# A change to a kernel

A Trainium2 kernel in Tile. Each change is traced through the code before it is run; then its result is given, and at the end why.

## The inputs

From the reference program:

~~~python
D_MODEL = 1024
BATCH = 1
SEQ = 1024
DEPTH = 1
SSM_HEADS = 16
SSM_HEAD_DIM = 64
SSM_WIDTH = SSM_HEADS * SSM_HEAD_DIM
SSM_GROUPS = 2
SSM_STATE = 128
CONV_WIDTH = 4
CHUNK = 128
CONV_DIM = SSM_WIDTH + 2 * SSM_GROUPS * SSM_STATE
ATT_HEADS = 16
ATT_HEAD_DIM = 64
ATT_WIDTH = ATT_HEADS * ATT_HEAD_DIM
Q_BLOCK = 128
MIX_WIDTH = SSM_WIDTH + ATT_WIDTH
D_FF = 4 * D_MODEL
SPLITS = [SSM_WIDTH,
          SSM_WIDTH + CONV_DIM,
          SSM_WIDTH + CONV_DIM + SSM_HEADS,
          SSM_WIDTH + CONV_DIM + SSM_HEADS + ATT_WIDTH,
          SSM_WIDTH + CONV_DIM + SSM_HEADS + 2 * ATT_WIDTH,
          SSM_WIDTH + CONV_DIM + SSM_HEADS + 3 * ATT_WIDTH]
IN_COLS = SPLITS[-1] + ATT_HEADS
DEEPNORM_ALPHA = (2.0 * DEPTH) ** 0.25
DEEPNORM_BETA = (8.0 * DEPTH) ** -0.25
LN_EPS = 1e-5
RMS_EPS = 1e-5
kernel_name = "hymba_ssd_fox_deepnorm_adaln"
_drawn_inputs = setup_inputs
def setup_inputs(seed: int = 0) -> dict:
    key = jax.random.key(seed)
    ks = jax.random.split(key, 24)
    f32 = jnp.float32
    nrm = lambda k, shape, s: jax.random.normal(k, shape, f32) * s
    dt0 = jnp.exp(jax.random.uniform(ks[6], (DEPTH, SSM_HEADS), f32,
                                     np.log(1e-3).astype(np.float32), np.log(1e-1).astype(np.float32)))
    return {
        "x": nrm(ks[0], (BATCH, SEQ, D_MODEL), 1.0),
        "c": nrm(ks[1], (BATCH, D_MODEL), 1.0),
        "w_ada": nrm(ks[2], (DEPTH, D_MODEL, 6 * D_MODEL), 0.5 * D_MODEL ** -0.5),
        "b_ada": nrm(ks[3], (DEPTH, 6 * D_MODEL), 0.01),
        "w_in": nrm(ks[4], (DEPTH, D_MODEL, IN_COLS), D_MODEL ** -0.5),
        "conv_w": nrm(ks[5], (DEPTH, CONV_WIDTH, CONV_DIM), CONV_WIDTH ** -0.5),
        "conv_b": nrm(ks[7], (DEPTH, CONV_DIM), 0.01),
        "dt_bias": dt0 + jnp.log(-jnp.expm1(-dt0)),
        "a_log": jnp.log(jax.random.uniform(ks[8], (DEPTH, SSM_HEADS), f32, 1.0, 16.0)),
        "d_skip": 1.0 + nrm(ks[9], (DEPTH, SSM_HEADS), 0.1),
        "ssm_norm_w": 1.0 + nrm(ks[10], (DEPTH, SSM_WIDTH), 0.05),
        "f_bias": jax.random.uniform(ks[11], (DEPTH, ATT_HEADS), f32, 1.0, 4.0),
        "attn_norm_w": 1.0 + nrm(ks[12], (DEPTH, ATT_WIDTH), 0.05),
        "w_out": nrm(ks[13], (DEPTH, MIX_WIDTH, D_MODEL), DEEPNORM_BETA * MIX_WIDTH ** -0.5),
        "ln1_g": 1.0 + nrm(ks[14], (DEPTH, D_MODEL), 0.05),
        "ln1_b": nrm(ks[15], (DEPTH, D_MODEL), 0.01),
        "w_ff_in": nrm(ks[16], (DEPTH, D_MODEL, D_FF), D_MODEL ** -0.5),
        "w_ff_out": nrm(ks[17], (DEPTH, D_FF, D_MODEL), DEEPNORM_BETA * D_FF ** -0.5),
        "ln2_g": 1.0 + nrm(ks[18], (DEPTH, D_MODEL), 0.05),
        "ln2_b": nrm(ks[19], (DEPTH, D_MODEL), 0.01),
    }
def setup_inputs(seed=0):
    import zlib
    import numpy as np
    out = dict(_drawn_inputs(seed))
    spreads = {}
    factors = {'b_ada': 3.593,
     'conv_b': 8.0,
     'ssm_norm_w': 3.402,
     'attn_norm_w': 3.369,
     'ln1_b': 5.587,
     'ln2_b': 5.694}
    for name, (base, spread) in spreads.items():
        noise = np.random.default_rng([zlib.crc32(name.encode()), seed]).standard_normal(out[name].shape)
        drawn = base * np.exp(spread * noise) if base else spread * noise
        out[name] = __import__('jax').numpy.asarray(drawn.astype(out[name].dtype))
    for name, factor in factors.items():
        out[name] = (out[name] * factor).astype(out[name].dtype)
    return out
~~~

## The kernel

This version passes the check below. Parts that the changes do not touch are left out, as marked.

~~~python
from contextlib import ExitStack, contextmanager
import concourse.bass as bass
import concourse.tile as tile
from concourse import mybir
from concourse.masks import make_identity
from concourse._compat import with_exitstack
F32 = mybir.dt.float32
F32R = mybir.dt.float32r
BF16 = mybir.dt.bfloat16
AF = mybir.ActivationFunctionType
ALU = mybir.AluOpType
PSUM = bass.MemoryType.PSUM
DRAM = bass.MemoryType.DRAM
P = 128
D = 1024
T = 1024
KT = D // P
TB = T // P
NH = 16
NPAIR = 8
NF = 32
ALPHA = 2.0 ** 0.25
LN_EPS = 1e-5
RMS_EPS = 1e-5
NEG = -1.0e30
TAPS = None
@with_exitstack
def layer_kernel(ctx, tc, x, xT, cols, rows3, w_ada, b_ada, w_in, w_dtf, w_out, ln_rows, w1, w2, out):
    nc = tc.nc
    def tap(name, t):
        if TAPS is not None and name in TAPS:
            shape = list(t.shape)
            o = nc.dram_tensor(f"tap_{name}", shape, F32, kind="ExternalOutput").ap()
            nc.sync.dma_start(out=o, in_=t)
    cst = ctx.enter_context(tc.tile_pool(name="cst", bufs=1))
    sb = ctx.enter_context(tc.tile_pool(name="sb", bufs=1))
    sm = ctx.enter_context(tc.tile_pool(name="sm", bufs=4))
    ps = ctx.enter_context(tc.tile_pool(name="ps", bufs=1, space=PSUM))
    dr = ctx.enter_context(tc.tile_pool(name="dr", bufs=1, space=DRAM))
    SLOTS = {"hx": 8, "qk": 8, "v": 4, "w": 3, "raw": 2, "P": 5, "pt": 4, "cum": 2, "misc": 3}
    def T4(tag, name, dt=F32, shape=(P, 1024)):
        return sb.tile(list(shape), dt, name=name, tag=tag, bufs=SLOTS[tag])
    def R4(tag, name, shape=(P, 1024)):
        return T4(tag, name, F32R, shape)
    PB = {"mm": 1, "S": 2, "t": 2, "o": 1}
    def PT(tag, name, shape=(P, 512), dt=F32):
        return ps.tile(list(shape), dt, name=name, tag=tag, bufs=PB[tag])
    def mm(o, l, r, start, stop):
        nc.tensor.matmul(o, l, r, start=start, stop=stop)
    def load(o, i):
        return nc.sync.dma_start(out=o, in_=i)
    store = load
    @contextmanager
    def after(ins):
        with tc.issue_after(ins.ins):
            yield
    def split(raw, hi, lo, hi_eng="pool", scale=None, lo_eng="dve"):
        if scale is None:
            if hi_eng == "pool":
                nc.gpsimd.tensor_scalar(hi, raw, 1.0, 1.0, op0=ALU.mult, op1=ALU.mult)
            elif hi_eng == "act":
                nc.scalar.copy(hi, raw)
            else:
                nc.vector.tensor_copy(hi, raw)
            eng = nc.vector if lo_eng == "dve" else nc.gpsimd
            eng.tensor_tensor(lo, raw, hi.bitcast(F32), op=ALU.subtract)
        else:
            nc.scalar.activation(hi, raw, AF.Copy, scale=scale)
            nc.vector.scalar_tensor_tensor(lo, raw, scale, hi.bitcast(F32), op0=ALU.mult, op1=ALU.subtract)
    identf = cst.tile([P, P], F32, name="identf")
    make_identity(nc, identf)
    identb = cst.tile([P, P], BF16, name="identb")
    nc.vector.tensor_copy(identb, identf)
    ones = cst.tile([P, P], F32, name="ones")
    nc.vector.memset(ones, 1.0)
    tri = cst.tile([P, P], F32, name="tri")
    nc.gpsimd.affine_select(tri, ones, pattern=[[1, P]], compare_op=ALU.is_ge, fill=0.0, base=0,
                            channel_multiplier=-1)
    maskf = cst.tile([P, P], F32, name="maskf")
    nc.vector.memset(maskf, 0.0)
    nc.gpsimd.affine_select(maskf, maskf, pattern=[[-1, P]], compare_op=ALU.is_ge, fill=NEG, base=0,
                            channel_multiplier=1)
    maskb = cst.tile([P, P], BF16, name="maskb")
    nc.vector.tensor_copy(maskb, maskf)
    mhalf = cst.tile([P, 8], F32, name="mhalf")
    nc.vector.memset(mhalf, -0.5)
    sgn = cst.tile([P, 32], F32, name="sgn")
    nc.vector.memset(sgn[:, :16], 1.0)
    nc.vector.memset(sgn[:, 16:], -1.0)
    col = cst.tile([P, 156], F32, name="col")
    load(col, cols)
    b_t = col[:, 8:56]
    cw = col[:, 56:104].rearrange("p (a b) -> p a b", b=4)
# ... lines 94 to 97 left out
    c_act = cst.tile([P, KT], F32, name="c_act")
    nc.scalar.activation(c_act, col[:, 0:8], AF.Silu)
    SH1, SC1, G1, SH2, SC2, G2 = range(6)
    mod_t = cst.tile([P, 6, KT], F32, name="mod_t")
    def ada_sum(sec, j, tag, name):
        raw = T4(tag, "raw_ada", shape=(P, KT, P))
        load(raw, w_ada[sec * 8 + j])
        nc.gpsimd.tensor_tensor(raw, raw, c_act.unsqueeze(2).broadcast_to([P, KT, P]), op=ALU.mult)
        red = sb.tile([P, P], F32, name="ada_red", tag="q2", bufs=4)
        nc.vector.tensor_reduce(red, raw.rearrange("p k c -> p c k"), axis=mybir.AxisListType.X, op=ALU.add)
        return red
    hT = []
    marks = {}
    ADA_TAGS = ["P"] * 5 + ["pt"] * 4 + ["cum"] * 2 + ["P"] * 5
    HI_DVE = 5
    PE_ADA = 2
    def h_tile(j):
        pst = PT("t", "ada_ps", (P, 2))
        for i, sec in enumerate((SC1, SH1)):
            if j < PE_ADA:
                raw = T4(ADA_TAGS[2 * j + i], "raw_ada", shape=(P, KT, P))
                load(raw, w_ada[sec * 8 + j])
                for k in range(KT):
                    mm(pst[:, i:i + 1], raw[:, k, :], c_act[:, k:k + 1], k == 0, k == KT - 1)
            else:
                mm(pst[:, i:i + 1], ada_sum(sec, j, ADA_TAGS[2 * j + i], "r"), ones[:, 0:1], True, True)
        nc.vector.scalar_tensor_tensor(mod_t[:, SC1, j:j + 1], pst[:, 0:1], 1.0, b_t[:, 8 + j:9 + j],
                                       op0=ALU.add, op1=ALU.add)
        nc.vector.tensor_tensor(mod_t[:, SH1, j:j + 1], pst[:, 1:2], b_t[:, j:j + 1], op=ALU.add)
        xt = T4("v", "xt")
        marks["xt"] = load(xt, xT[j * P:(j + 1) * P, :])
        nc.scalar.activation(xt, xt, AF.Identity, scale=mod_t[:, SC1, j:j + 1], bias=mod_t[:, SH1, j:j + 1])
        t = sb.tile([P, 2, T], F32R, name="h_hl", tag="hx", bufs=SLOTS["hx"])
        split(xt, t[:, 0, :], t[:, 1, :], "dve" if j >= HI_DVE else "act")
        hT.append((t[:, 0, :], t[:, 1, :]))
    g_rows = {}
    gsum = {}
    def ada_rest(sec, j):
        red = ada_sum(sec, j, "raw", "r")
        yield
        pst = PT("mm", "adar_ps", (P, P))
        if sec in (G1, G2):
            mm(pst, ones, red, True, True)
            if j == 0:
                gsum[sec] = dr.tile([P, 1024], F32, name=f"grow{sec}")
            g = sb.tile([P, P], F32, name="ada_g", tag="q2", bufs=4)
            nc.vector.tensor_copy(g, pst)
            load(gsum[sec][:, j * P:(j + 1) * P], g)
        else:
            mm(pst[:, 0:1], red, ones[:, 0:1], True, True)
# ... lines 148 to 150 left out
    def ada_some(n):
        for g in pend:
            next(g, None)
        pend.clear()
        for _ in range(min(n, len(rest))):
            g = ada_rest(*rest.pop(0))
            next(g)
            pend.append(g)
    def w_prep(src, hi_eng="pool", tag="w"):
        raw = T4("raw", "raw_w", shape=(P, KT, P))
        ld = load(raw, src)
        w = []
        for kh in range(2):
            t = R4(tag, "w_hl", (P, 2, 4, P))
            split(raw[:, kh * 4:kh * 4 + 4, :], t[:, 0], t[:, 1], hi_eng)
            w.append(t)
        return w, ld
    def wk_(w, k):
        return w[k // 4][:, 0, k % 4, :], w[k // 4][:, 1, k % 4, :]
    def proj(w, half, M=P, o=None, tag="mm", ks=range(KT)):
        if o is None:
            o = PT(tag, "mm_ps")
        ts = slice(half * 512, half * 512 + 512)
        for k in ks:
            whi, wlo = wk_(w, k)
            mm(o[:M], whi, hT[k][0][:, ts], k == 0, False)
            mm(o[:M], whi, hT[k][1][:, ts], False, False)
            mm(o[:M], wlo, hT[k][0][:, ts], False, k == KT - 1)
        return o
# ... lines 180 to 184 left out
    ZI, XI, QI, KI, VI = 0, 8, 20, 28, 36
# ... lines 186 to 188 left out
    row3 = cst.tile([P, 48], F32, name="row3")
# ... lines 190 to 193 left out
    for half in range(2):
# ... lines 195 to 199 left out
    dtn = cst.tile([P, 8, 32], F32, name="dtn")
# ... lines 201 to 217 left out
    an = cst.tile([P, 16], F32, name="an")
    nc.scalar.activation(an, alog, AF.Exp)
    al = cst.tile([P, 8, 32], F32, name="al")
# ... lines 221 to 227 left out
    cs = cst.tile([P, 8, 32], F32, name="cs")
    tot = cst.tile([P, 8, 32], F32, name="tot")
    nc.vector.tensor_copy(tot, ttp)
    nc.vector.tensor_copy(cs, csp)
    dte = cst.tile([P, 8, 16], F32, name="dte")
    nc.vector.tensor_tensor(dte, tot[:, :, :16], cs[:, :, :16], op=ALU.subtract)
    nc.scalar.activation(dte, dte, AF.Exp)
    etot = cst.tile([P, 8, 16], F32, name="etot")
    nc.scalar.activation(etot, tot[:, :, :16], AF.Exp)
    rowd = dr.tile([32, T], F32, name="rowd")
    def row_form(first):
        rows = T4("misc", "rows")
        for hb in range(2):
            rp = PT("t", "r_ps")
            for b in range(4):
                nc.tensor.transpose(rp[:16, b * P:(b + 1) * P], cs[:, hb * 4 + b, first:first + 16], identf)
            nc.vector.tensor_copy(rows[:16, hb * 512:hb * 512 + 512], rp[:16])
        load(rowd[first:first + 16, :], rows[:16])
    row_form(0)
    def forget_rows():
        off = cst.tile([P, 8, 16], F32, name="off")
        nc.vector.tensor_copy(off[:, 0, :], tot[:, 0, 16:])
        for b in range(1, 7):
            nc.vector.tensor_tensor(off[:, b, :], off[:, b - 1, :], tot[:, b, 16:], op=ALU.add)
        nc.vector.tensor_tensor(cs[:, 1:, 16:], cs[:, 1:, 16:], off[:, 0:7, :], op=ALU.add)
        row_form(16)
# ... lines 254 to 262 left out
        for half in range(2):
# ... lines 264 to 273 left out
    def z_tile(i):
        w, _ = w_prep(w_in[ZI + i])
        z = T4("qk", "z_s")
        for half in range(2):
            o = proj(w, half, tag="t")
            nc.scalar.activation(z[:, half * 512:half * 512 + 512], o, AF.Silu)
        return z
    persist = ["P", "P", "P", "P", "P", "pt"]
    CT, BN, CBM = [], [], []
    def group_prep(g):
        wb = w_first[0] if g == 0 else None
        bT = conv_tile(8 + g, "qk", "qk", wb, PT("S", "b_ps", (P, 1024)) if g == 0 else None)
        cT = conv_tile(10 + g, "qk", persist[3 * g], None, PT("S", "c_ps", (P, 1024)) if g == 0 else None)
        bn = T4(persist[3 * g + 1], "b_nat", shape=(P, 8, P))
# ... lines 288 to 299 left out
    yd = dr.tile([16, P, T], F32, name="yd")
# ... lines 301 to 346 left out
    FR_AT = 0
# ... lines 348 to 350 left out
    xz = [(conv_tile(0, "qk", "qk", w_x), z_tile(0))]
    for p in range(NPAIR - 1):
        wn = w_prep(w_in[XI + p + 1])[0]
        ssd(p, *xz[p])
        xz.append((conv_tile(p + 1, "qk", "qk", wn), z_tile(p + 1)))
# ... lines 356 to 360 left out
    def qkv(p, st):
        ws = [w_prep(w_in[QI + p])]
        yield
        for n, idx, scale in (("q", KI + p, 0.125), ("k", VI + p, 1.0), ("v", None, None)):
# ... lines 365 to 372 left out
            for half in range(2):
# ... lines 374 to 378 left out
                if idx is not None:
                    e = sm.tile([P, 512], F32, name="qk_e", tag="o_half", bufs=2)
# ... lines 381 to 390 left out
        for half in range(2):
# ... lines 392 to 400 left out
    def probs(st, h, g, cum):
# ... lines 402 to 404 left out
        for i in range(2):
            tb = 2 * g + i
            W = (tb + 1) * P
# ... lines 408 to 423 left out
            m = sm.tile([P, 4], F32, name="m", tag="m", bufs=6)
# ... lines 425 to 432 left out
    def swap(st, h, g):
        q1 = st["q"][h]
        t0 = 2 * g * P
        q2 = sb.tile([P, 256], F32R, name="q2", tag="q2", bufs=4)
        store(q2[0:64, :].bitcast(F32), q1[64:128, t0:t0 + 256].bitcast(F32))
        store(q2[64:128, :].bitcast(F32), q1[0:64, t0:t0 + 256].bitcast(F32))
        st.setdefault("q2", {})[h, g] = q2
    def weigh(st, h, g, pts, og):
        for cc in range(g + 1):
            last = cc == g
# ... lines 443 to 459 left out
    def finish(p, g, o, yT):
        gs = slice(g * 256, g * 256 + 256)
        for h in range(2):
            mine = slice(h * 64, h * 64 + 64)
            other = slice(64 - h * 64, 128 - h * 64)
            ot = sm.tile([P, 256], F32, name="o_half", tag="o_2", bufs=2)
            nc.scalar.copy(ot[mine, :], o[other, h, :])
            nc.vector.tensor_tensor(yT[mine, gs], o[mine, h, :], ot[mine, :], op=ALU.add)
        if g == 3:
# ... lines 469 to 471 left out
            if p == NPAIR - 1:
                marks["last"] = ld
    def mod_row(sec, tag, name):
        g = T4(tag, name)
        bb = T4("v", "b_row")
        load(g, gsum[sec])
        load(bb, b_ada[sec * 1024:(sec + 1) * 1024].unsqueeze(0).broadcast_to([P, 1024]))
        nc.vector.scalar_tensor_tensor(g, g, 1.0, bb, op0=ALU.add, op1=ALU.add)
        return g
    def row(i, tag, name):
        r = T4(tag, name) if tag != "hx" else sb.tile([P, 1024], F32, name=name, tag="hx", bufs=SLOTS["hx"])
        load(r, ln_rows[i:i + 1, :].broadcast_to([P, 1024]))
        return r
    def wout_prep(k, tag):
        raw = T4("raw", "raw_o")
        load(raw, w_out[k * P:(k + 1) * P, :])
        if tag == "hx":
            t = sb.tile([P, 2, 1024], F32R, name="wo_hl", tag="hx", bufs=SLOTS["hx"])
# ... lines 490 to 499 left out
    def y_block(part, tb, rtag):
        raw = T4(rtag, "y_raw", shape=(P, KT, P))
# ... lines 502 to 509 left out
        red = sb.tile([P, P], F32, name="sq_red", tag="q2", bufs=4)
        nc.vector.tensor_reduce(red, raw.rearrange("p k t -> p t k"), axis=mybir.AxisListType.X, op=ALU.add)
        return [parts, red]
    def y_rms(y):
        o = PT("S" if "last" in marks else "t", "rms_ps", (P, 2))
        mm(o[:, 0:1], y[1], ones[:, 0:1], True, True)
        r = sm.tile([P, 2], F32, name="r_rms", tag="r_rms", bufs=4)
        nc.vector.tensor_scalar(r[:, 0:1], o[:, 0:1], 1.0 / 1024.0, RMS_EPS, op0=ALU.mult, op1=ALU.add)
        nc.gpsimd.tensor_tensor(r[:, 1:2], r[:, 0:1], mhalf[:, 0:1], op=ALU.pow)
        y[1] = r[:, 1:2]
    def out_mm(o, y, wo, half, ks):
        ds = slice(half * 512, half * 512 + 512)
        for k in ks:
            yhi, ylo = y[0][k // 4][:, 0, k % 4, :], y[0][k // 4][:, 1, k % 4, :]
            mm(o, yhi, wo[k][0][:, ds], k == 0, False)
            mm(o, yhi, wo[k][1][:, ds], False, False)
            mm(o, ylo, wo[k][0][:, ds], False, k == KT - 1)
    u0d = dr.tile([TB, P, D], F32, name="u0d")
    def out_ssm(part1):
# ... lines 529 to 533 left out
        for tb in range(TB):
            u = T4("misc", "u0")
            nxt = None
            for half in range(2):
# ... lines 538 to 549 left out
                yield
            store(u0d[tb], u)
            y = nxt
            tags = ["qk"] * 4 + ["pt"] * 2 + ["v", "w"]
            if tb == 1:
                with after(marks["y", 0, 2]):
                    part1["wo"] = [wout_prep(8 + k, tags[k]) for k in range(2)]
            if "last" in marks:
                with after(marks["y", 0, min(tb + 1, TB - 1)]):
                    k = len(part1["wo"])
                    part1["wo"] += [wout_prep(8 + i, tags[i]) for i in range(k, min(k + WO_STEP, KT))]
            if tb == Y1_AT:
                part1["y"] = y_block(1, 0, "cum")
    PIECES = {p: (0, 3, 1, 3) for p in range(NPAIR)}
    PIECES[6] = (2, 2, 3, 1)
    PIECES[7] = (0, 1, 2, 3)
    WO_STEP = 3
    Y1_AT = 5
    SSD_AT = 3
    QK_DONE = 13
    Q_DONE = 9
    part1 = {}
    sts = [dict() for _ in range(NPAIR)]
    for i, _ in enumerate(qkv(0, sts[0])):
        if i == SSD_AT:
            ssd(NPAIR - 1, *xz[NPAIR - 1])
# ... lines 576 to 579 left out
    def start(unit):
        p, g, h = unit
        if g == 0 and h == 0:
            for hh in range(2):
                cum = T4("cum", "cumrow")
                marks["cum"] = load(cum, rowd[16 + 2 * p + hh:17 + 2 * p + hh, :].broadcast_to([P, T]))
                cums[hh] = cum
            ys[p] = T4("misc", "y_attT")
        return probs(sts[p], h, g, cums[h])
    done = {}
    def fills():
        for p in range(1, NPAIR):
            done[p] = 0
            for _ in qkv(p, sts[p]):
                done[p] += 1
                yield
            done[p] = 99
        yield from out_ssm(part1)
    fill = fills()
    def fill_to(p, count):
        while done.get(p, 0) < count:
            next(fill)
    swap(sts[0], 0, 0)
    swap(sts[0], 1, 0)
    pts = start(units[0])
    ops = None
    for n, (p, g, h) in enumerate(units):
        if g == 3 and h == 1 and p + 1 < NPAIR:
            fill_to(p + 1, QK_DONE if p + 1 < NPAIR - 1 else 99)
        if n + 2 < len(units):
            p2, g2, h2_ = units[n + 2]
            if g2 == 0 and h2_ == 0:
                fill_to(p2, Q_DONE)
            swap(sts[p2], h2_, g2)
        nxt = start(units[n + 1]) if n + 1 < len(units) else None
        for _ in range(PIECES[p][g]):
            next(fill, None)
        if g == 0 and h == 0 and p:
            fill_to(p, 99)
        if h == 0:
            ops = PT("o", "o_ps", (P, 2, 256))
        weigh(sts[p], h, g, pts, ops[:, h, :])
        if h == 1:
            finish(p, g, ops, ys[p])
            if g in (1, 3) or p == 7:
                ada_some(2)
        pts = nxt
    g2t = cst.tile([P, 8], F32, name="g2t")
    b2t = cst.tile([P, 8], F32, name="b2t")
# ... lines 629 to 631 left out
    def norm(u, o=None, act=False):
        st = sm.tile([P, 2, 6], F32, name="bn", tag="bn", bufs=2)
        mv = sm.tile([P, 4], F32, name="mv", tag="mv", bufs=2)
        for i in range(2):
            ds = slice(i * 512, i * 512 + 512)
            if o is not None:
                nc.vector.tensor_tensor(u[:, ds], u[:, ds], o[i], op=ALU.add)
            nc.vector.bn_stats(st[:, i, :], u[:, ds])
        nc.vector.bn_aggr(mv[:, 0:2], st)
        nc.vector.tensor_scalar(mv[:, 2:3], mv[:, 1:2], LN_EPS, None, op0=ALU.add)
        nc.gpsimd.tensor_tensor(mv[:, 3:4], mv[:, 2:3], mhalf[:, 0:1], op=ALU.pow)
        if act is None:
            return mv
        if act:
            nc.vector.scalar_tensor_tensor(mv[:, 2:3], mv[:, 0:1], -1.0, mv[:, 3:4], op0=ALU.mult, op1=ALU.mult)
            nc.scalar.activation(u, u, AF.Identity, bias=mv[:, 2:3], scale=mv[:, 3:4])
        else:
            nc.vector.tensor_scalar(u, u, mv[:, 0:1], mv[:, 3:4], op0=ALU.subtract, op1=ALU.mult)
    for _ in fill:
        pass
    wo = part1["wo"]
    g1row = mod_row(G1, "v", "g1row")
    x2d = dr.tile([TB, P, D], F32, name="x2d")
    h2 = [[[sb.tile([P, 4, 512], F32R, name="h2_hl", tag="hx", bufs=SLOTS["hx"]) for _ in range(2)]
           for _ in range(2)] for _ in range(2)]
    def to_h2(tb, u):
        ts = slice(tb % 4 * P, (tb % 4 + 1) * P)
        for hb in range(2):
            tp = PT("S", "t_ps")
            ht = sm.tile([P, 4, P], F32, name="h2_t", tag="o_half", bufs=2)
            for b in range(4):
                k = hb * 4 + b
                nc.tensor.transpose(tp[:, b * P:(b + 1) * P], u[:, k * P:(k + 1) * P], identf)
            for b in range(4):
                k = hb * 4 + b
                nc.scalar.activation(ht[:, b, :], tp[:, b * P:(b + 1) * P], AF.Identity, bias=b2t[:, k:k + 1],
                                     scale=g2t[:, k:k + 1])
            hi, lo = h2[tb // 4][hb]
            split(ht, hi[:, :, ts], lo[:, :, ts], "act")
        store(x2d[tb], u)
    y = part1["y"]
    y_rms(y)
    before = None
    for tb in range(TB):
        ynext = y_block(1, tb + 1, "cum") if tb + 1 < TB else None
        u = T4("misc", "u1")
        load(u, u0d[tb])
        xt = T4("raw", "x_t")
        load(xt, x[tb * P:(tb + 1) * P, :])
        for half in range(2):
            ds = slice(half * 512, half * 512 + 512)
            o = PT(("mm", "o", "t", "t")[(2 * tb + half) % 4], "mm_ps")
            out_mm(o, y, wo, half, range(KT))
            if half == 1 and ynext is not None:
                y_rms(ynext)
            nc.vector.scalar_tensor_tensor(u[:, ds], o, y[1], u[:, ds], op0=ALU.mult, op1=ALU.add)
            nc.gpsimd.tensor_tensor(u[:, ds], u[:, ds], g1row[:, ds], op=ALU.mult)
            nc.vector.scalar_tensor_tensor(u[:, ds], xt[:, ds], ALPHA, u[:, ds], op0=ALU.mult, op1=ALU.add)
        norm(u)
        if before is not None:
            to_h2(*before)
        before = (tb, u)
        y = ynext
    to_h2(*before)
    acctags = ["pt"] * 4 + ["P"] * 3 + ["cum"]
    acc = [None] * TB
    with after(marks["y", 1, 7]):
        g2row = mod_row(G2, "cum", "g2row")
    def ff1(f):
        with after(marks["y", 1, 7]):
            w, _ = w_prep(w1[f], tag=("w", "P")[f % 2])
        ahi = R4("qk", "a_hi")
        alo = R4("qk", "a_lo")
        for half in range(2):
            hs = slice(half * 512, half * 512 + 512)
            o = PT(("mm", "t", "o", "t")[(2 * f + half) % 4], "mm_ps")
            for k in range(KT):
                xhi, xlo = (t[:, k % 4, :] for t in h2[half][k // 4])
                whi, wlo = wk_(w, k)
                mm(o, whi, xhi, k == 0, False)
                mm(o, whi, xlo, False, False)
                mm(o, wlo, xhi, False, k == KT - 1)
            r = sm.tile([P, 512], F32, name="ffr", tag="o_half", bufs=2)
            nc.scalar.activation(r, o, AF.Relu)
            nc.gpsimd.tensor_tensor(r, r, r, op=ALU.mult)
            nc.scalar.copy(ahi[:, hs], r)
            nc.vector.tensor_tensor(alo[:, hs], r, ahi[:, hs].bitcast(F32), op=ALU.subtract)
        return ahi, alo
    def w2_prep(f, tag):
        raw = T4("raw", "raw_w2")
        with after(marks["y", 1, 7]):
            load(raw, w2[f * P:(f + 1) * P, :])
        nc.gpsimd.tensor_tensor(raw, raw, g2row, op=ALU.mult)
        hi = R4(tag, "w2_hi")
        lo = R4(tag, "w2_lo")
        split(raw, hi, lo, "act")
        return hi, lo
    groups = [2] * 14 + [4]
    f = 0
    for gi, gf in enumerate(groups):
        final = gi == len(groups) - 1
        a = []
        w = []
        for i in range(gf):
            a.append(ff1(f))
            w.append(w2_prep(f, "v" if i < 2 else "misc" if i == 2 else "w"))
            f += 1
        if final:
            with after(marks["y", 1, 7]):
                ln2g = row(2, "hx", "ln2g")
                ln2b = row(3, "hx", "ln2b")
        for tb in range(TB):
            ts = slice(tb * P, (tb + 1) * P)
            last = final and tb == TB - 1
            if last:
                oh = [PT("S", "s_ps"), PT("S", "s_ps")]
            else:
                o = PT("S", "s_ps", (P, 1024))
                oh = [o[:, :512], o[:, 512:]]
            for half in range(2):
                ds = slice(half * 512, half * 512 + 512)
                for i in range(gf):
                    mm(oh[half], a[i][0][:, ts], w[i][0][:, ds], i == 0, False)
                    mm(oh[half], a[i][0][:, ts], w[i][1][:, ds], False, False)
                    mm(oh[half], a[i][1][:, ts], w[i][0][:, ds], False, i == gf - 1)
            u = acc[tb]
            if gi == 1 and tb == 0:
                with after(marks["y", 1, 7]):
                    ln1g = row(0, "misc", "ln1g")
                    ln1b = row(1, "misc", "ln1b")
                nc.gpsimd.tensor_scalar(ln1g, ln1g, ALPHA, 1.0, op0=ALU.mult, op1=ALU.mult)
                nc.gpsimd.tensor_scalar(ln1b, ln1b, ALPHA, 1.0, op0=ALU.mult, op1=ALU.mult)
            if gi == tb + 1:
                x2 = T4("misc", "x2")
                load(x2, x2d[tb])
                nc.gpsimd.tensor_tensor(x2, x2, ln1g, op=ALU.mult)
                nc.gpsimd.tensor_tensor(x2, x2, ln1b, op=ALU.add)
                nc.gpsimd.tensor_tensor(u, u, x2, op=ALU.add)
            if gi == 0:
                u = acc[tb] = T4(acctags[tb], "ffacc")
                nc.scalar.copy(u, o)
            elif not final:
                nc.vector.tensor_tensor(u, u, o, op=ALU.add)
            else:
                if last:
                    mv = norm(u, oh, act=None)
                    for hf in range(2):
                        ds = slice(hf * 512, hf * 512 + 512)
                        nc.vector.scalar_tensor_tensor(u[:, ds], u[:, ds], mv[:, 0:1], ln2g[:, ds], op0=ALU.subtract,
                                                       op1=ALU.mult)
                        nc.vector.scalar_tensor_tensor(u[:, ds], u[:, ds], mv[:, 3:4], ln2b[:, ds], op0=ALU.mult,
                                                       op1=ALU.add)
                        store(out[ts, ds], u[:, ds])
                    continue
                norm(u, oh, act=True)
                for hf, eng in enumerate((nc.gpsimd, nc.vector)):
                    ds = slice(hf * 512, hf * 512 + 512)
                    eng.tensor_tensor(u[:, ds], u[:, ds], ln2g[:, ds], op=ALU.mult)
                    eng.tensor_tensor(u[:, ds], u[:, ds], ln2b[:, ds], op=ALU.add)
                    store(out[ts, ds], u[:, ds])
_OUTS = [((1024, 1024), "float32")]
def prepare(inputs):
    import numpy as np
    n = {k: np.asarray(v) for k, v in inputs.items()}
    cc = np.ascontiguousarray
    def cols(w, first, count):
        return w[:, first:first + count * 128].reshape(8, 128, count, 128).transpose(2, 1, 0, 3)
    x = n["x"][0]
    w_in = n["w_in"][0]
    zc, xb, dtc, qc = 0, 1024, 2560, 2576
    fc = qc + 3 * 1024
    order = np.concatenate([cols(w_in, zc, 8), cols(w_in, xb, 12), cols(w_in, qc, 24)], axis=0)
    w_dtf = np.concatenate([w_in[:, dtc:dtc + 16], w_in[:, fc:fc + 16]], axis=1)
    t8 = lambda v: v.reshape(-1, 128).T
    return {
        "x": cc(x),
        "xT": cc(x.T),
        "cols": cc(np.concatenate([
            t8(n["c"][0]), t8(n["b_ada"][0]), n["conv_w"][0].reshape(4, 12, 128).transpose(2, 1, 0).reshape(128, 48),
            t8(n["conv_b"][0]), t8(np.repeat(n["d_skip"][0], 64)), t8(n["ssm_norm_w"][0]), t8(n["attn_norm_w"][0]),
            t8(n["ln1_g"][0]), t8(n["ln1_b"][0])], axis=1)),
        "rows3": cc(np.concatenate([n["dt_bias"][0], n["f_bias"][0], n["a_log"][0]])),
        "w_ada": cc(cols(n["w_ada"][0], 0, 48)),
        "b_ada": cc(n["b_ada"][0]),
        "w_in": cc(order),
        "w_dtf": cc(w_dtf.reshape(8, 128, 32).transpose(1, 0, 2)),
        "w_out": cc(n["w_out"][0]),
        "ln_rows": cc(np.stack([n["ln1_g"][0], n["ln1_b"][0], n["ln2_g"][0], n["ln2_b"][0]])),
        "w1": cc(cols(n["w_ff_in"][0], 0, 32)),
        "w2": cc(n["w_ff_out"][0]),
    }
def kernel(**inputs):
    import concourse.bacc as bacc
    from concourse.bass_utils import run_bass_kernel_spmd
    nc = bacc.Bacc("TRN2", target_bir_lowering=False, num_devices=1)
    laid = prepare(inputs)
    arrays, args = {}, []
    for name, a in laid.items():
        arrays[f"in_{name}_dram"] = a
        args.append(nc.dram_tensor(f"in_{name}_dram", a.shape, mybir.dt.from_np(a.dtype), kind="ExternalInput").ap())
    for i, (shape, dtype) in enumerate(_OUTS):
        args.append(nc.dram_tensor(f"out_{i}_dram", shape, F32, kind="ExternalOutput").ap())
    with tile.TileContext(nc, schedule_with_timeline_sim=True) as tc:
        layer_kernel(tc, *args)
    r = run_bass_kernel_spmd(nc, [arrays], core_ids=[0])
    return r.results[0]["out_0_dram"].reshape(1, 1024, 1024)
~~~

## The check

Each version is built for the chip and then run in the instruction-level simulator with its race detector on. The run must end, and the outputs must be finite and agree with the reference within bounds. A version can fail by a data race, a semaphore race, a deadlock, NaN or inf, wrong values, a read of memory that it has not written, or a refusal by the build. The simulator fills memory that was never written with NaN and refuses most reads of bytes that still belong to an earlier tile. Tile gives a tile its slot at its first write; tiles of one tag take their slots in the order in which the code first writes them, while other ready work may be reordered; a deadlock over slots is found when the kernel is built.

## Change 1, to the kernel above

~~~diff
--- before.py
+++ after.py
@@ -37,7 +37,7 @@
     sm = ctx.enter_context(tc.tile_pool(name="sm", bufs=4))
     ps = ctx.enter_context(tc.tile_pool(name="ps", bufs=1, space=PSUM))
     dr = ctx.enter_context(tc.tile_pool(name="dr", bufs=1, space=DRAM))
-    SLOTS = {"hx": 8, "qk": 8, "v": 4, "w": 3, "raw": 2, "P": 5, "pt": 4, "cum": 2, "misc": 3}
+    SLOTS = {"hx": 8, "qk": 8, "v": 4, "w": 3, "raw": 2, "P": 5, "pt": 4, "cum": 2, "misc": 3, "ex": 3}
     def T4(tag, name, dt=F32, shape=(P, 1024)):
         return sb.tile(list(shape), dt, name=name, tag=tag, bufs=SLOTS[tag])
     def R4(tag, name, shape=(P, 1024)):
@@ -652,22 +652,48 @@
     wo = part1["wo"]
     g1row = mod_row(G1, "v", "g1row")
     x2d = dr.tile([TB, P, D], F32, name="x2d")
-    h2 = [[[sb.tile([P, 4, 512], F32R, name="h2_hl", tag="hx", bufs=SLOTS["hx"]) for _ in range(2)]
-           for _ in range(2)] for _ in range(2)]
+    def add(eng, o, a, b):
+        eng.tensor_tensor(o, a, b, op=ALU.add)
+    def sub(eng, o, a, b):
+        eng.tensor_tensor(o, a, b, op=ALU.subtract)
+    def HX(name, dt=F32, shape=(P, 4, 512)):
+        return sb.tile(list(shape), dt, name=name, tag="hx", bufs=SLOTS["hx"])
+    hb_hl = {o: [HX("h2_hl", F32R, (P, 2, 2, 512)) for _ in range(2)] for o in (1, 2, 3)}
+    hf = [HX("h2_f") for _ in range(2)]
+    t2f = [T4("ex", "h2_t2", shape=(P, 2, 512)) for _ in range(2)]
+    t3f = [T4(tag, "h2_t3", shape=(P, 2, 512)) for tag in ("ex", "P")]
     def to_h2(tb, u):
-        ts = slice(tb % 4 * P, (tb % 4 + 1) * P)
+        js = slice(tb % 4 * P, (tb % 4 + 1) * P)
+        eng = nc.vector if tb == TB - 1 else nc.gpsimd
+        hts = []
         for hb in range(2):
             tp = PT("S", "t_ps")
-            ht = sm.tile([P, 4, P], F32, name="h2_t", tag="o_half", bufs=2)
             for b in range(4):
                 k = hb * 4 + b
                 nc.tensor.transpose(tp[:, b * P:(b + 1) * P], u[:, k * P:(k + 1) * P], identf)
+            if tb < 4:
+                ht = hf[hb][:, :, js]
+            else:
+                ht = sm.tile([P, 4, P], F32, name="h2_t", tag="o_half", bufs=2)
             for b in range(4):
                 k = hb * 4 + b
                 nc.scalar.activation(ht[:, b, :], tp[:, b * P:(b + 1) * P], AF.Identity, bias=b2t[:, k:k + 1],
                                      scale=g2t[:, k:k + 1])
-            hi, lo = h2[tb // 4][hb]
-            split(ht, hi[:, :, ts], lo[:, :, ts], "act")
+            hts.append(ht)
+            o = (1, 2)[hb] if tb < 4 else (None, 3)[hb]
+            if o:
+                for i in range(2):
+                    t = hb_hl[o][i]
+                    split(ht[:, 2 * i:2 * i + 2, :], t[:, :, 0, js], t[:, :, 1, js], "act")
+        if tb >= 4:
+            b12, b22 = hts
+            for i in range(2):
+                ks = slice(2 * i, 2 * i + 2)
+                t1, t4 = hf[0][:, ks, js], hf[1][:, ks, js]
+                sub(eng, t1, b12[:, ks, :], t1)
+                sub(eng, t3f[i][:, :, js], b22[:, ks, :], b12[:, ks, :])
+                sub(eng, t2f[i][:, :, js], b22[:, ks, :], t1)
+                sub(eng, t4, t4, t2f[i][:, :, js])
         store(x2d[tb], u)
     y = part1["y"]
     y_rms(y)
@@ -693,102 +719,283 @@
         before = (tb, u)
         y = ynext
     to_h2(*before)
-    acctags = ["pt"] * 4 + ["P"] * 3 + ["cum"]
-    acc = [None] * TB
-    with after(marks["y", 1, 7]):
-        g2row = mod_row(G2, "cum", "g2row")
-    def ff1(f):
-        with after(marks["y", 1, 7]):
-            w, _ = w_prep(w1[f], tag=("w", "P")[f % 2])
-        ahi = R4("qk", "a_hi")
-        alo = R4("qk", "a_lo")
-        for half in range(2):
-            hs = slice(half * 512, half * 512 + 512)
-            o = PT(("mm", "t", "o", "t")[(2 * f + half) % 4], "mm_ps")
-            for k in range(KT):
-                xhi, xlo = (t[:, k % 4, :] for t in h2[half][k // 4])
-                whi, wlo = wk_(w, k)
-                mm(o, whi, xhi, k == 0, False)
-                mm(o, whi, xlo, False, False)
-                mm(o, wlo, xhi, False, k == KT - 1)
-            r = sm.tile([P, 512], F32, name="ffr", tag="o_half", bufs=2)
-            nc.scalar.activation(r, o, AF.Relu)
-            nc.gpsimd.tensor_tensor(r, r, r, op=ALU.mult)
-            nc.scalar.copy(ahi[:, hs], r)
-            nc.vector.tensor_tensor(alo[:, hs], r, ahi[:, hs].bitcast(F32), op=ALU.subtract)
-        return ahi, alo
-    def w2_prep(f, tag):
-        raw = T4("raw", "raw_w2")
-        with after(marks["y", 1, 7]):
-            load(raw, w2[f * P:(f + 1) * P, :])
-        nc.gpsimd.tensor_tensor(raw, raw, g2row, op=ALU.mult)
-        hi = R4(tag, "w2_hi")
-        lo = R4(tag, "w2_lo")
-        split(raw, hi, lo, "act")
-        return hi, lo
-    groups = [2] * 14 + [4]
-    f = 0
-    for gi, gf in enumerate(groups):
-        final = gi == len(groups) - 1
-        a = []
-        w = []
-        for i in range(gf):
-            a.append(ff1(f))
-            w.append(w2_prep(f, "v" if i < 2 else "misc" if i == 2 else "w"))
-            f += 1
-        if final:
+    NP = NF // 2
+    NS = NP - 2
+    DOUBLES = (2, 2, 2, 1)
+    adr = [dr.tile([7, P, 2, 512], F32, name=f"ad{i}") for i in range(NS // 2)]
+    adl = dr.tile([4, P, 1024], F32, name="adl")
+    def hop(o, k):
+        t = hb_hl[o]
+        if len(t) == 2:
+            return t[k // 2][:, k % 2, 0, :], t[k // 2][:, k % 2, 1, :]
+        return t[k][:, 0, :], t[k][:, 1, :]
+    def h_split(o, src, tags):
+        hb_hl[o] = []
+        for k in range(4):
+            t = R4(tags[k], "h2_s", (P, 2, 512))
+            split(src(k), t[:, 0, :], t[:, 1, :], "act")
+            hb_hl[o].append(t)
+    optags = ["P", "misc", "P", "v", "P", "misc", "P", "w", "P", "misc", "v"]
+    opn = [0]
+    def w1_ops(n):
+        tag = ("raw", "cum")[n % 2]
+        r = []
+        for i in range(2):
+            t = T4(tag, "raw_w", shape=(P, KT, P))
             with after(marks["y", 1, 7]):
-                ln2g = row(2, "hx", "ln2g")
-                ln2b = row(3, "hx", "ln2b")
-        for tb in range(TB):
-            ts = slice(tb * P, (tb + 1) * P)
-            last = final and tb == TB - 1
+                load(t, w1[2 * n + i])
+            r.append(t)
+        a11, a12, a21, a22 = r[0][:, 0:4, :], r[0][:, 4:8, :], r[1][:, 0:4, :], r[1][:, 4:8, :]
+        def op(src):
+            t = R4(optags[opn[0] % len(optags)], "w_op", (P, 2, 4, P))
+            opn[0] += 1
+            split(src, t[:, 0], t[:, 1], "act")
+            return t
+        yield 1, op(a11)
+        yield 2, op(a12)
+        s3 = sm.tile([P, 4, P], F32, name="w_s3", tag="o_half", bufs=2)
+        sub(nc.gpsimd, s3, a11, a21)
+        add(nc.gpsimd, a21, a21, a22)
+        sub(nc.gpsimd, a11, a21, a11)
+        sub(nc.gpsimd, a12, a12, a11)
+        yield 5, op(a21)
+        yield 6, op(a11)
+        yield 4, op(a22)
+        yield 7, op(s3)
+        yield 3, op(a12)
+    class Pair:
+        def __init__(self, n):
+            self.n = n
+            self.w = w1_ops(n)
+            if n % 2:
+                xy, zv = PT("S", "f_ps", (P, 1024)), PT("S", "f_ps", (P, 1024))
+                self.bank = {"X": xy[:, :512], "Y": xy[:, 512:], "Z": zv[:, :512], "V": zv[:, 512:]}
+            else:
+                self.bank = {b: PT(t, "f_ps") for b, t in zip("XYZV", ("mm", "o", "t", "t"))}
+            self.e = [T4("ex", "f_e", shape=(P, 2, 512)) for _ in range(2)]
+            self.c = HX("a_c")
+            self.s = None
+        def product(self, bank, first, last):
+            o = self.bank[bank]
+            i, w = next(self.w)
+            for k in range(4):
+                bhi, blo = hop(i, k)
+                whi, wlo = w[:, 0, k, :], w[:, 1, k, :]
+                for m, (l, r) in enumerate(((whi, bhi), (whi, blo), (wlo, bhi))):
+                    nc.tensor.matmul(o, l, r, start=first and k == 0 and m == 0, stop=last and k == 3 and m == 2,
+                                     skip_group_check=True)
+        def run(self, steps):
+            bank, (e0, e1), c = self.bank, self.e, self.c
+            p1, p5, u2, u3 = e0[:, 0, :], e0[:, 1, :], e1[:, 0, :], e1[:, 1, :]
+            def square(i):
+                nc.vector.scalar_tensor_tensor(c[:, i, :], c[:, i, :], 0.0, c[:, i, :], op0=ALU.max, op1=ALU.mult)
+            for st in steps:
+                if st == 1:
+                    self.product("X", True, False)
+                    nc.scalar.copy(p1, bank["X"])
+                elif st == 2:
+                    self.product("Y", True, True)
+                    add(nc.vector, c[:, 0, :], bank["Y"], p1)
+                    square(0)
+                elif st == 5:
+                    self.product("Z", True, False)
+                    nc.scalar.copy(p5, bank["Z"])
+                elif st == 6:
+                    self.product("X", False, False)
+                    nc.scalar.copy(u2, bank["X"])
+                elif st == 4:
+                    self.product("V", True, True)
+                elif st == 7:
+                    self.product("X", False, True)
+                    nc.scalar.copy(u3, bank["X"])
+                    add(nc.vector, c[:, 1, :], bank["V"], u3)
+                    square(1)
+                    add(nc.vector, c[:, 2, :], p5, u3)
+                    square(2)
+                elif st == 3:
+                    self.product("Z", False, True)
+                    add(nc.vector, c[:, 3, :], bank["Z"], u2)
+                    square(3)
+                    self.out()
+        def out(self):
+            n, c = self.n, self.c
+            if n >= NS:
+                f = 2 * (n - NS)
+                for i, (ff, th) in enumerate(((0, 0), (1, 0), (1, 1), (0, 1))):
+                    store(adl[f + ff, :, th * 512:th * 512 + 512], c[:, i, :])
+                return
+            ad, at = adr[n // 2], n % 2
+            store(ad[0:3, :, at, :].rearrange("o p c -> p o c"), c[:, 0:3, :])
+            s = HX("a_s")
+            a11, a12, a22, a21 = (c[:, i, :] for i in range(4))
+            add(nc.gpsimd, s[:, 0, :], a21, a22)
+            sub(nc.gpsimd, s[:, 1, :], s[:, 0, :], a11)
+            sub(nc.gpsimd, s[:, 2, :], a11, a21)
+            sub(nc.gpsimd, s[:, 3, :], a12, s[:, 1, :])
+            store(ad[3:7, :, at, :].rearrange("o p c -> p o c"), s)
+    ORDER = (1, 2, 5, 6, 4, 7, 3)
+    first = [Pair(0), Pair(1)]
+    for p in first:
+        p.run(ORDER[:2])
+    h_split(5, lambda k: hf[0][:, k, :], ["qk"] * 4)
+    h_split(6, lambda k: t2f[k // 2][:, k % 2, :], ["qk"] * 4)
+    h_split(4, lambda k: hf[1][:, k, :], ["v", "v", "w", "w"])
+    h_split(7, lambda k: t3f[k // 2][:, k % 2, :], ["pt"] * 4)
+    for p in first:
+        p.run(ORDER[2:])
+    for n in range(2, NP):
+        Pair(n).run(ORDER)
+    AD = {1: 0, 2: 1, 4: 2, 5: 3, 6: 4, 7: 5, 3: 6}
+    wtags = ["raw", "raw", "cum", "cum", "ex", "ex", "ex", "w", "w", "w"]
+    wn = [0]
+    w2r = w2.rearrange("(n i p) d -> p i n d", i=2, p=P)
+    def w2_double(d):
+        r = {}
+        for key, i, h in ((11, 0, 0), (22, 1, 1), (21, 1, 0), (12, 0, 1)):
+            t = T4(wtags[wn[0] % len(wtags)], "raw_w2", shape=(P, 2, 512))
+            wn[0] += 1
+            with after(marks["y", 1, 7]):
+                load(t, w2r[:, i, 2 * d:2 * d + 2, h * 512:h * 512 + 512])
+            r[key] = t
+        return r
+    def pieces(r):
+        yield 1, r[11]
+        yield 3, r[22]
+        yield 2, r[21]
+        sub(nc.gpsimd, r[11], r[12], r[11])
+        sub(nc.gpsimd, r[12], r[22], r[12])
+        sub(nc.gpsimd, r[22], r[22], r[11])
+        yield 6, r[22]
+        yield 7, r[12]
+        yield 5, r[11]
+        sub(nc.gpsimd, r[21], r[21], r[22])
+        yield 4, r[21]
+    Q = {}
+    atags = ["pt", "P"]
+    d0 = 0
+    for gi, gd in enumerate(DOUBLES):
+        last = gi == len(DOUBLES) - 1
+        ds_ = range(d0, d0 + gd)
+        d0 += gd
+        its = [pieces(w2_double(d)) for d in ds_]
+        for step in range(7):
+            ops = []
+            for d, it in zip(ds_, its):
+                i, src = next(it)
+                bhl = [R4("qk", "w2_op", (P, 2, 512)) for _ in range(2)]
+                split(src, bhl[0], bhl[1], "act")
+                al_ = T4("v", "a_ld", shape=(P, 2, 512))
+                load(al_, adr[d][AD[i]])
+                ahl = [R4(t, "a_op", (P, 2, 512)) for t in atags]
+                split(al_, ahl[0], ahl[1], "act")
+                ops.append((ahl, bhl))
+            if gi == 0:
+                Q[i] = HX("q_acc")
+            for jj in range(2):
+                o = PT("S", "s_ps", (P, 1024))
+                for h in range(2):
+                    js = slice((2 * jj + h) * P, (2 * jj + h + 1) * P)
+                    oh = o[:, h * 512:h * 512 + 512]
+                    todo = [(l, r) for ahl, bhl in ops for n in range(2)
+                            for l, r in ((ahl[0][:, n, js], bhl[0][:, n, :]), (ahl[0][:, n, js], bhl[1][:, n, :]),
+                                         (ahl[1][:, n, js], bhl[0][:, n, :]))]
+                    for m, (l, r) in enumerate(todo):
+                        mm(oh, l, r, m == 0, m == len(todo) - 1)
+                q = Q[i][:, 2 * jj:2 * jj + 2, :].rearrange("p j c -> p (j c)")
+                if gi == 0:
+                    nc.scalar.copy(q, o)
+                else:
+                    add(nc.vector, q, q, o)
             if last:
-                oh = [PT("S", "s_ps"), PT("S", "s_ps")]
-            else:
-                o = PT("S", "s_ps", (P, 1024))
-                oh = [o[:, :512], o[:, 512:]]
-            for half in range(2):
-                ds = slice(half * 512, half * 512 + 512)
-                for i in range(gf):
-                    mm(oh[half], a[i][0][:, ts], w[i][0][:, ds], i == 0, False)
-                    mm(oh[half], a[i][0][:, ts], w[i][1][:, ds], False, False)
-                    mm(oh[half], a[i][1][:, ts], w[i][0][:, ds], False, i == gf - 1)
-            u = acc[tb]
-            if gi == 1 and tb == 0:
-                with after(marks["y", 1, 7]):
-                    ln1g = row(0, "misc", "ln1g")
-                    ln1b = row(1, "misc", "ln1b")
-                nc.gpsimd.tensor_scalar(ln1g, ln1g, ALPHA, 1.0, op0=ALU.mult, op1=ALU.mult)
-                nc.gpsimd.tensor_scalar(ln1b, ln1b, ALPHA, 1.0, op0=ALU.mult, op1=ALU.mult)
-            if gi == tb + 1:
+                if i == 2:
+                    add(nc.vector, Q[2], Q[2], Q[1])
+                elif i == 6:
+                    add(nc.vector, Q[6], Q[6], Q[1])
+                elif i == 7:
+                    add(nc.vector, Q[7], Q[7], Q[6])
+                elif i == 5:
+                    add(nc.vector, Q[3], Q[3], Q[6])
+                    add(nc.vector, Q[3], Q[3], Q[5])
+                    add(nc.vector, Q[5], Q[5], Q[7])
+                elif i == 4:
+                    add(nc.vector, Q[4], Q[4], Q[7])
+        if gi == 0:
+            with after(marks["y", 1, 7]):
+                ln1g = row(0, "misc", "ln1g")
+                ln1b = row(1, "misc", "ln1b")
+            nc.gpsimd.tensor_scalar(ln1g, ln1g, ALPHA, 1.0, op0=ALU.mult, op1=ALU.mult)
+            nc.gpsimd.tensor_scalar(ln1b, ln1b, ALPHA, 1.0, op0=ALU.mult, op1=ALU.mult)
+            resd = dr.tile([TB, P, D], F32, name="resd")
+            for tb in range(TB):
                 x2 = T4("misc", "x2")
                 load(x2, x2d[tb])
                 nc.gpsimd.tensor_tensor(x2, x2, ln1g, op=ALU.mult)
                 nc.gpsimd.tensor_tensor(x2, x2, ln1b, op=ALU.add)
-                nc.gpsimd.tensor_tensor(u, u, x2, op=ALU.add)
-            if gi == 0:
-                u = acc[tb] = T4(acctags[tb], "ffacc")
-                nc.scalar.copy(u, o)
-            elif not final:
-                nc.vector.tensor_tensor(u, u, o, op=ALU.add)
+                store(resd[tb], x2)
+        if gi == 2:
+            with after(marks["y", 1, 7]):
+                g2row = mod_row(G2, "misc", "g2row")
+                ln2g = row(2, "misc", "ln2g")
+                ln2b = row(3, "misc", "ln2b")
+    fa, fw = [], []
+    for i in range(4):
+        al_ = T4("v", "a_ld")
+        load(al_, adl[i])
+        ahl = [R4(t, "a_op") for t in atags]
+        split(al_, ahl[0], ahl[1], "act")
+        fa.append(ahl)
+        f = 2 * NS + i
+        rw = T4(wtags[i], "raw_w2")
+        with after(marks["y", 1, 7]):
+            load(rw, w2[f * P:(f + 1) * P, :])
+        nc.gpsimd.tensor_tensor(rw, rw, g2row, op=ALU.mult)
+        whl = [R4("qk", "w2_op") for _ in range(2)]
+        split(rw, whl[0], whl[1], "act")
+        fw.append(whl)
+    def norm2(us, oh):
+        st = sm.tile([P, 2, 6], F32, name="bn", tag="bn", bufs=2)
+        mv = sm.tile([P, 4], F32, name="mv", tag="mv", bufs=2)
+        for i in range(2):
+            add(nc.vector, us[i], us[i], oh[i])
+            nc.vector.bn_stats(st[:, i, :], us[i])
+        nc.vector.bn_aggr(mv[:, 0:2], st)
+        nc.vector.tensor_scalar(mv[:, 2:3], mv[:, 1:2], LN_EPS, None, op0=ALU.add)
+        nc.gpsimd.tensor_tensor(mv[:, 3:4], mv[:, 2:3], mhalf[:, 0:1], op=ALU.pow)
+        return mv
+    for tb in range(TB):
+        us = [Q[i][:, tb % 4, :] for i in ((2, 3) if tb < 4 else (4, 5))]
+        rs = T4(("w", "ex")[tb % 2], "res")
+        with after(marks["y", 1, 7]):
+            load(rs, resd[tb])
+        for h, u in enumerate(us):
+            ds = slice(h * 512, h * 512 + 512)
+            nc.gpsimd.tensor_tensor(u, u, g2row[:, ds], op=ALU.mult)
+            add(nc.gpsimd, u, u, rs[:, ds])
+    for tb in range(TB):
+        ts = slice(tb * P, (tb + 1) * P)
+        us = [Q[i][:, tb % 4, :] for i in ((2, 3) if tb < 4 else (4, 5))]
+        last = tb == TB - 1
+        oh = [PT("S", "s_ps"), PT("S", "s_ps")]
+        for half in range(2):
+            ds = slice(half * 512, half * 512 + 512)
+            for i in range(4):
+                mm(oh[half], fa[i][0][:, ts], fw[i][0][:, ds], i == 0, False)
+                mm(oh[half], fa[i][0][:, ts], fw[i][1][:, ds], False, False)
+                mm(oh[half], fa[i][1][:, ts], fw[i][0][:, ds], False, i == 3)
+        mv = norm2(us, oh)
+        if not last:
+            nc.vector.scalar_tensor_tensor(mv[:, 2:3], mv[:, 0:1], -1.0, mv[:, 3:4], op0=ALU.mult, op1=ALU.mult)
+        for h, u in enumerate(us):
+            ds = slice(h * 512, h * 512 + 512)
+            if last:
+                nc.vector.scalar_tensor_tensor(u, u, mv[:, 0:1], ln2g[:, ds], op0=ALU.subtract, op1=ALU.mult)
+                nc.vector.scalar_tensor_tensor(u, u, mv[:, 3:4], ln2b[:, ds], op0=ALU.mult, op1=ALU.add)
             else:
-                if last:
-                    mv = norm(u, oh, act=None)
-                    for hf in range(2):
-                        ds = slice(hf * 512, hf * 512 + 512)
-                        nc.vector.scalar_tensor_tensor(u[:, ds], u[:, ds], mv[:, 0:1], ln2g[:, ds], op0=ALU.subtract,
-                                                       op1=ALU.mult)
-                        nc.vector.scalar_tensor_tensor(u[:, ds], u[:, ds], mv[:, 3:4], ln2b[:, ds], op0=ALU.mult,
-                                                       op1=ALU.add)
-                        store(out[ts, ds], u[:, ds])
-                    continue
-                norm(u, oh, act=True)
-                for hf, eng in enumerate((nc.gpsimd, nc.vector)):
-                    ds = slice(hf * 512, hf * 512 + 512)
-                    eng.tensor_tensor(u[:, ds], u[:, ds], ln2g[:, ds], op=ALU.mult)
-                    eng.tensor_tensor(u[:, ds], u[:, ds], ln2b[:, ds], op=ALU.add)
-                    store(out[ts, ds], u[:, ds])
+                eng = (nc.gpsimd, nc.vector)[h]
+                nc.scalar.activation(u, u, AF.Identity, bias=mv[:, 2:3], scale=mv[:, 3:4])
+                eng.tensor_tensor(u, u, ln2g[:, ds], op=ALU.mult)
+                eng.tensor_tensor(u, u, ln2b[:, ds], op=ALU.add)
+            store(out[ts, ds], u)
 _OUTS = [((1024, 1024), "float32")]
 def prepare(inputs):
     import numpy as np
@@ -823,7 +1030,7 @@
 def kernel(**inputs):
     import concourse.bacc as bacc
     from concourse.bass_utils import run_bass_kernel_spmd
-    nc = bacc.Bacc("TRN2", target_bir_lowering=False, num_devices=1)
+    nc = bacc.Bacc("TRN2", target_bir_lowering=False, num_devices=1, dynamic_dma_scratch_size=1024)
     laid = prepare(inputs)
     arrays, args = {}, []
     for name, a in laid.items():
~~~

### Trace

1. The hunks in order.
- SLOTS gains "ex": 3. With T4's default shape that is 3 x 4 KiB per partition.
- After the mixer: `add`, `sub` and `HX` are defined. `hb_hl` declares tiles (P,2,2,512), `hf` declares (P,4,512), both in "hx". `t2f` is in "ex"; `t3f` is in "ex" and "P".
- `to_h2`: columns `js`, direct writes to `hf` for tb < 4, hi/lo splits for operands 1, 2 and 3, and differences into `hf`, `t2f` and `t3f` for tb >= 4.
- The feed-forward loop is replaced by `w1_ops`, `Pair` (seven products on banks X, Y, Z, V; stores to `adr` and `adl`), `h_split`, `w2_double`, `pieces`, `Q` accumulators in "hx", and a last four-block part with `norm2`.
- `kernel`: `dynamic_dma_scratch_size=1024`.

2. Space. Large tags: hx 8 x 8 = 64 KiB, qk 32, v 16, w 12, raw 8, P 20, pt 16, cum 8, misc 12, which is 188 KiB. "q2" adds 4, o_half 4 and o_2 2. "ex" adds 12. The printed constants come to roughly 8 KiB. That is near 218 KiB. The Trainium skill's SBUF page gives 224 KiB active per partition, less 16 KiB of descriptor scratch. The new argument asks for a scratch of 1024, so about 223 KiB may remain. No overflow follows from the printed lines. Every printed DMA goes through `nc.sync`, which does not use the software descriptor ring.

3. Shapes in "hx". The earlier maximum is `[P, 2, T]` at four bytes: 8192 bytes. `(P,2,2,512)` is 2048 elements, 8192 bytes; `(P,4,512)` is the same. The slots do not grow.

4. Algebra of the first stage. With T1 = B12-B11, T3 = B22-B12, T2 = B22-T1, and `t4` = B21-T2, the four subtractions in `to_h2` read the old `hf[0]` before replacing it and use the new t1 for T2. On the weight side a21 becomes S1 = A21+A22, a11 becomes S2 = S1-A11, a12 becomes A12-S2, and s3 = A11-A21 is taken before a21 changes. Does overwriting a11 spoil product 1? `yield 1, op(a11)` issues the split first, and Tile's dependencies order the later write after it. Products: X holds P1, then P1+P6, then +P7; Z holds P5, then P5+P3; V holds A22*(B21-T2). The results Y+P1, V+U3, P5+U3 and Z+U2 are C11, C21, C22 and C12. The algebra holds.

5. Bank state. X is started by product 1 with `start=True` on k == 0, m == 0; products 6 and 7 pass `first=False`. Each of X, Y, Z and V is 512 fp32 wide, one bank, whether from "mm", "o", "t", "t" or a half of an "S" tile. The PSUM page says a `first_mm` matmul clears bits in its own bank only, and that a synchronised partial read is allowed. Each partial sum is read by a copy that depends on the matmuls before it and precedes those after it. This closes.

6. "ex" slots. `t2f[0]`, `t2f[1]` and `t3f[0]` hold all three. Pair 0's `e0` is first written by `nc.scalar.copy(p1, bank["X"])`, before `h_split(6, ...)` and `h_split(7, ...)` in the code. Can that block for ever? The splits read `t2f` and `t3f` and write "qk" and "pt" tiles. They do not need p1, so they are ready work that can go ahead of the copy. First writes in "ex" then run e0 of pair 0, e0 of pair 1, e1 of pair 0, e1 of pair 1. The fourth waits for pair 0's tiles, whose readers are pair 0's own steps. As far as "ex" goes there is no cycle.

7. "hx" slots at the start of the pairs. `hb_hl` has `range(2)` tiles for each of `o in (1, 2, 3)`: six. `hf` has two. Total 8 of 8, all first written in `to_h2`. `h_split` replaces entries 5, 6, 4 and 7 only. So `hop(1, k)`, `hop(2, k)` and `hop(3, k)` read the six `hb_hl` tiles in every pair up to n = 15. Six slots stay held until pair 15's products.

8. First writes in "hx" after that. `first = [Pair(0), Pair(1)]`, then both run `ORDER[:2]`, which is steps 1 and 2. Step 2 does `add(nc.vector, c[:, 0, :], bank["Y"], p1)`. c of pair 0 gets one `hf` slot once its `hf` tile is released by `h_split(5, ...)` or `h_split(4, ...)`; c of pair 1 gets the other. These splits depend on neither c, so both can be placed. Now 6 + c0 + c1 = 8.

9. Pair 0 runs `ORDER[2:]`: 5, 6, 4, 7, 3, then `self.out()`. There n = 0 < NS = 14, so `s = HX("a_s")` is made and first written by `add(nc.gpsimd, s[:, 0, :], a21, a22)`. This needs a ninth "hx" slot. Which of the eight can come free?
- c0: its readers include `sub(nc.gpsimd, s[:, 1, :], s[:, 0, :], a11)` and the other writes into s0, which need s0 to be placed.
- c1: its release needs pair 1's `out()`, which writes s1 from c1. s1 is an "hx" tile written after s0, so it cannot be placed first.
- the six `hb_hl` tiles: their release needs the products of pairs 2 to 15. Even if products ran ahead, pair 2's c is another "hx" tile after s0, and its banks X, Y, Z and V are the "mm", "o" and "t" slots again. Those are drained by steps that write c and by e tiles, so the later pairs cannot finish.
None can be released.

10. Could c1 be placed after s0 instead, leaving a slot? Tiles of one tag are first written in code order, and c1's first write stands in the loop over `ORDER[:2]`, before the loop over `ORDER[2:]`. So c1 comes before s0 on every schedule. In the later loop, `Pair(n).run(ORDER)` alone needs c and s, exactly 6 + 2 = 8. The two interleaved first pairs are where the count reaches nine.

11. The rest, briefly. In the second stage `Q` holds seven "hx" tiles, within 8 once the pairs are finished. Each group's `pieces` puts a difference into a tile after the split that read it. `norm2` and the stores write slices that are filled beforehand. `resd` is written in group 0 and read at the end. How conv_tile, y_block, out_ssm and wout_prep use tags is left out; the "hx" count does not rest on them, since it concerns tiles live after the mixer.

12. Forecast. The certain fault is the slot cycle at `a_s` of pair 0: six `hb_hl` tiles, c0 and c1 hold all eight "hx" slots, and every release lies behind the tile that waits. It is independent of timing and is found while the kernel is built, before any value is computed. No competing fault was established.

Verdict before the run: it deadlocks (chance of passing: 4 in 100).

### Result

The version deadlocked.

~~~text
DeadlockException: Deadlock detected!
Tile a_s_10135 (needed by I-10136, InstTensorTensor from kernel.py::656) is waiting for a slot of tag 'hx' of pool 'sb' (bufs=8); all of that tag's slots are held by a_c_9917, a_c_9922, h2_hl_8990, h2_hl_8991, h2_hl_8992, h2_hl_8993, h2_hl_8994, h2_hl_8995.
Tile raw_w_10938 (needed by I-10939, InstDMACopy from kernel.py::51) is waiting for a slot of tag 'cum' of pool 'sb' (bufs=2); all of that tag's slots are held by raw_w_10660, raw_w_10662.
Tile w_op_10749 (needed by I-10750, InstTensorCopy from kernel.py::62) is waiting for a slot of tag 'w' of pool 'sb' (bufs=3); all of that tag's slots are held by h2_s_10027, h2_s_10030, w_op_10542.
Tile raw_w_11078 (needed by I-11079, InstDMACopy from kernel.py::51) is waiting for a slot of tag 'raw' of pool 'sb' (bufs=2); all of that tag's slots are held by raw_w_10800, raw_w_10802.
Tile w_op_10820 (needed by I-10821, InstTensorCopy from kernel.py::62) is waiting for a slot of tag 'v' of pool 'sb' (bufs=4); all of that tag's slots are held by h2_s_10021, h2_s_10024, w_op_10596, w_op_10680.
Tile f_ps_10516 (needed by I-10545, InstMatmult from kernel.py::785) is waiting for a slot of tag 'o' of pool 'ps' (bufs=1); all of that tag's slots are held by f_ps_10238.
Tile f_ps_10517 (needed by I-10567, InstMatmult from kernel.py::785) is waiting for a slot of tag 't' of pool 'ps' (bufs=2); all of that tag's slots are held by f_ps_10239, f_ps_10240.
Tile w_op_10702 (needed by I-10703, InstTensorCopy from kernel.py::62) is waiting for a slot of tag 'P' of pool 'sb' (bufs=5); all of that tag's slots are held by w_op_10440, w_op_10471, w_op_10564, w_op_10611, w_op_10664.
Tile f_ps_10655 (needed by I-10667, InstMatmult from kernel.py::785) is waiting for a slot of tag 'S' of pool 'ps' (bufs=2); all of that tag's slots are held by f_ps_10377, f_ps_10378.
[cut]
~~~

## Trying a fix

Step 9 of the trace already found this fault, and step 10 its order: `a_s_10135` is pair 0's s; `a_c_9917` and `a_c_9922` are c0 and c1; the six `h2_hl` tiles are `hb_hl`. The repair must move c1's first write behind s0's, so step 2 leaves the first loop.

~~~diff
--- before.py
+++ after.py
@@ -837,5 +837,5 @@
     first = [Pair(0), Pair(1)]
     for p in first:
-        p.run(ORDER[:2])
+        p.run(ORDER[:1])
     h_split(5, lambda k: hf[0][:, k, :], ["qk"] * 4)
     h_split(6, lambda k: t2f[k // 2][:, k % 2, :], ["qk"] * 4)
@@ -843,5 +843,5 @@
     h_split(7, lambda k: t3f[k // 2][:, k % 2, :], ["pt"] * 4)
     for p in first:
-        p.run(ORDER[2:])
+        p.run(ORDER[1:])
     for n in range(2, NP):
         Pair(n).run(ORDER)
~~~

First writes in "hx" now run c0, s0, c1, s1: six `hb_hl` tiles plus two is eight, and c1 waits only for readers of c0 that can finish. Both `e0` tiles still wait for the splits of `t2f` and `t3f`, which need neither. `optags` rotates in a new order, but "v" keeps two slots and "w" one for weights. Seven `Q` tiles fit later. Space and the accuracy of the seven-product form stay untested, a moderate risk. Chance of passing: 83 in 100.

The patched version passed the check.

The pass bears out that the order c0, s0, c1, s1, which follows from the code, builds and runs in the simulator; the patched version was not run on a chip. The patch cures the fault for the check. It gives up the writing of step 2 for both pairs ahead of the `h_split` calls. "must move c1's first write" is too strong: s in another tag would also avoid a ninth `"hx"` tile, if that tag had room. "waits only for readers of c0" is false: s0's slot may free first.

## Why change 1 failed

The deciding rule is the check's: tiles of one tag are first written in code order. A slot can therefore pass to a later tile only when the release of an earlier one does not itself lie behind that tile.

Before the change, the eight `h2_hl` tiles filled `"hx"` too. The next tiles of the tag, `ln2g` and `ln2b`, came after the last `ff1`, the reader of those eight, so their slots could always come free.

On a chip. The build stops while the instructions are being ordered, so no program exists and nothing reaches a chip.

The trace in hindsight. The forecast was right, by the real cause. Steps 7 to 9 decided it, and step 10 fixed the order c1 before s0.

Step 11 is false in "puts a difference into a tile after the split that read it": `r[12]` is overwritten before any split reads it; its earlier reader is `sub(nc.gpsimd, r[11], r[12], r[11])`. The data is still right.

Step 2 is low in "roughly 8 KiB": the printed `cst` tiles come to 9,520 bytes, and with 210 KiB of larger tags the sum is about 219.3 KiB.

The patched version settles, for the checker, the doubts on space, on `"ex"` and on the partial PSUM sums. No second fault showed.

To carry over. When a change interleaves loop bodies, count the long-lived tiles of the tag plus every body's tile that is first written before the first body finishes and cannot be released by then, then add the next tile that this body must write in order to release its own. If those tiles are all first written before that next tile and their releases all lie behind it, and the sum exceeds the tag's slots, the build deadlocks.
